# Store path of the row softmax: flattened views and the split of the output stores

A Trainium2 kernel in Tile, reviewed for correctness before it was run.

## The reference

~~~python
import numpy as np
def setup_inputs():
    batch, seq, dim = 16, 1024, 512
    return {
        "x": np.random.randn(batch, seq, dim).astype(np.float32),
    }
def reference(x: np.ndarray) -> np.ndarray:
    temp = 0.5
    x_scaled = x / temp
    x_max = np.max(x_scaled, axis=-1, keepdims=True)
    exp_x = np.exp(x_scaled - x_max)
    return (exp_x / np.sum(exp_x, axis=-1, keepdims=True)).astype(np.float32)
import numpy as _np_drawn
_drawn = setup_inputs
def setup_inputs():
    _np_drawn.random.seed(32153532)
    return _drawn()
~~~

## The kernel before

This version passed the check below.

~~~python
from contextlib import ExitStack
import concourse.bass as bass
import concourse.tile as tile
from concourse import bass_utils, mybir
from concourse._compat import with_exitstack
@with_exitstack
def kernel_body(
    ctx: ExitStack,
    tc: tile.TileContext,
    x: bass.AP,
    out: bass.AP,
):
    nc = tc.nc
    fp32 = mybir.dt.float32
    P = nc.NUM_PARTITIONS
    AX = mybir.AxisListType.X
    EXP = mybir.ActivationFunctionType.Exp
    COPY = mybir.ActivationFunctionType.Copy
    MAX = mybir.AluOpType.max
    D = x.shape[-1]
    xf = x.flatten_outer_dims()
    of = out.flatten_outer_dims()
    N = xf.shape[0]
    G = 16
    C = N // (P * G)
    assert C * P * G == N
    xr = xf.rearrange("(c p g) d -> c p g d", p=P, g=G)
    outr = of.rearrange("(c p g) d -> c p g d", p=P, g=G)
    WHOLE = [(0, G)]
    LOADS = [[(0, 4), (4, G)]] + [WHOLE] * 6 + [[(0, G - 1)]]
    BLOCKS = [[(0, 4), (4, 8), (8, G)]] + [WHOLE] * 6 + [[(0, 8), (8, G)]]
    STORES = [WHOLE] * 8
    BMAX = 16
    BUFS = 6
    data = ctx.enter_context(tc.tile_pool(name="data", bufs=BUFS))
    stats = ctx.enter_context(tc.tile_pool(name="stats", bufs=6))
    ctx.enter_context(tc.manual_schedule())
    warm = stats.tile([P, 1], fp32, name="warm", bufs=1)
    nc.vector.memset(warm, 0.0)
    nc.scalar.activation(out=warm, in_=warm, func=EXP)
    chunks = {}
    blocks = [(c, lo, hi) for c in range(C) for lo, hi in BLOCKS[c]]
    n = len(blocks)
    biases, sums, recips = {}, {}, {}
    finished = []
    def load(c):
        if c < BUFS:
            chunks[c] = data.tile([P, G, D], fp32, name="xt")
        else:
            chunks[c] = chunks[c - BUFS]
        xt = chunks[c]
        for lo, hi in LOADS[c]:
            part = nc.sync.dma_start(out=xt[:, lo:hi, :], in_=xr[c][:, lo:hi, :])
            finished.append(part.ins.name)
    def shift(i):
        c, lo, hi = blocks[i]
        if c not in chunks:
            load(c)
        b = hi - lo
        negmax = stats.tile([P, BMAX], fp32, name="negmax")
        nc.vector.tensor_reduce(
            negmax[:, 0:b], chunks[c][:, lo:hi, :], axis=AX, op=MAX, negate=True
        )
        biases[i] = stats.tile([P, BMAX], fp32, name="bias")
        nc.vector.tensor_scalar_mul(biases[i][:, 0:b], negmax[:, 0:b], 2.0)
    def load_last_row(signal):
        seen = stats.tile([P, 1], fp32, name="seen", bufs=1)
        copied = nc.gpsimd.tensor_copy(out=seen, in_=signal)
        finished.append(copied.ins.name)
        c = C - 1
        halves = "p (h d) -> p h d"
        to = chunks[c - BUFS][:, G - 1, :].rearrange(halves, h=2)
        of_ = xr[c][:, G - 1, :].rearrange(halves, h=2)
        for p0, p1 in ((P - 2, P), (0, P - 2)):
            part = nc.gpsimd.dma_start(
                out=to[p0:p1], in_=of_[p0:p1], max_dma_last_dim=2 * D
            )
            finished.append(part.ins.name)
    def exponentials(i, rows):
        c, lo, hi = blocks[i]
        if i not in sums:
            sums[i] = stats.tile([P, BMAX], fp32, name="sums")
        for g in rows:
            row = chunks[c][:, lo + g, :]
            nc.scalar.activation(
                out=row,
                in_=row,
                func=EXP,
                bias=biases[i][:, g : g + 1],
                scale=2.0,
                accum_out=sums[i][:, g : g + 1],
            )
            if c == BUFS - 1 and g == 10:
                load_last_row(sums[i][:, g : g + 1])
    def scale_vector(i):
        c, lo, hi = blocks[i]
        b = hi - lo
        k = b - b // 8
        recips[i] = stats.tile([P, BMAX], fp32, name="recip")
        nc.vector.reciprocal(recips[i][:, 0:b], sums[i][:, 0:b])
        rows = chunks[c][:, lo : lo + k, :]
        last = nc.vector.tensor_mul(
            rows, rows, recips[i][:, 0:k].unsqueeze(2).broadcast_to((P, k, D))
        )
        if i == n - 1:
            finished.append(last.ins.name)
    def scale_scalar(i):
        c, lo, hi = blocks[i]
        b = hi - lo
        for g in range(b - b // 8, b):
            row = chunks[c][:, lo + g, :]
            last = nc.scalar.activation(
                out=row, in_=row, func=COPY, scale=recips[i][:, g : g + 1]
            )
            if i == n - 1:
                finished.append(last.ins.name)
    def store(i):
        c, _, end = blocks[i]
        for lo, hi in STORES[c]:
            if hi == end:
                part = nc.scalar.dma_start(
                    out=outr[c][:, lo:hi, :], in_=chunks[c][:, lo:hi, :]
                )
                if c < C - 1:
                    finished.append(part.ins.name)
    shift(0)
    shift(1)
    def rows(i):
        c, lo, hi = blocks[i]
        cut = hi - lo - (2 if c == 1 else 0)
        return range(cut), range(cut, hi - lo)
    exponentials(0, rows(0)[0])
    for i in range(n):
        if i + 1 < n:
            exponentials(i + 1, rows(i + 1)[0])
        scale_vector(i)
        scale_scalar(i)
        if i + 2 < n:
            shift(i + 2)
        store(i)
        if i + 1 < n:
            exponentials(i + 1, rows(i + 1)[1])
    seen = nc.sync.nop()
    info = mybir.DependencyInfo(
        mybir.DependencyClass.Sync, mybir.DependencyReason.DATA
    )
    for name in finished:
        tc.add_manual_dep(seen.ins, name, info, reason="leaves one wait for the end")
_INS = ['x']
_OUTS = [((16, 1024, 512), 'float32')]
def kernel(**inputs):
    import numpy as _np
    import concourse.bacc as _bacc
    import concourse.tile as _tile
    from concourse import mybir as _mybir
    from concourse.bass_utils import run_bass_kernel_spmd as _run
    nc = _bacc.Bacc("TRN2", target_bir_lowering=False, num_devices=1)
    arrays, args = {}, []
    for name in _INS:
        a = _np.ascontiguousarray(inputs[name])
        if a.dtype.kind in "iu":
            a = a.astype(_np.int64)
        arrays[f"in_{name}_dram"] = a
        args.append(nc.dram_tensor(f"in_{name}_dram", a.shape, _mybir.dt.from_np(a.dtype), kind="ExternalInput").ap())
    for i, (shape, dtype) in enumerate(_OUTS):
        dt = _mybir.dt.from_np(_np.dtype(dtype))
        args.append(nc.dram_tensor(f"out_{i}_dram", shape, dt, kind="ExternalOutput").ap())
    with _tile.TileContext(nc) as tc:
        kernel_body(tc, *args)
    r = _run(nc, [arrays], core_ids=[0])
    got = tuple(r.results[0][f"out_{i}_dram"] for i in range(len(_OUTS)))
    return got[0]
~~~

## The change

The stores now view each chunk as one flat run of `G * D` elements per partition, both in SBUF and in DRAM, so a store may be cut at any element instead of only between rows. Chunk 0 goes out as a short head of `D // 4` elements, 512 bytes per partition, followed by the rest. Every other chunk still leaves in one transfer, after its last block has been scaled. The loads, the arithmetic and the single wait before the end stay as they were.

~~~diff
--- before.py
+++ after.py
@@ -28,9 +28,9 @@
     outr = of.rearrange("(c p g) d -> c p g d", p=P, g=G)
     WHOLE = [(0, G)]
     LOADS = [[(0, 4), (4, G)]] + [WHOLE] * 6 + [[(0, G - 1)]]
     BLOCKS = [[(0, 4), (4, 8), (8, G)]] + [WHOLE] * 6 + [[(0, 8), (8, G)]]
-    STORES = [WHOLE] * 8
+    HEAD = D // 4
     BMAX = 16
     BUFS = 6
     data = ctx.enter_context(tc.tile_pool(name="data", bufs=BUFS))
     stats = ctx.enter_context(tc.tile_pool(name="stats", bufs=6))
@@ -115,15 +115,16 @@
             if i == n - 1:
                 finished.append(last.ins.name)
     def store(i):
         c, _, end = blocks[i]
-        for lo, hi in STORES[c]:
-            if hi == end:
-                part = nc.scalar.dma_start(
-                    out=outr[c][:, lo:hi, :], in_=chunks[c][:, lo:hi, :]
-                )
-                if c < C - 1:
-                    finished.append(part.ins.name)
+        if end < G:
+            return
+        flat = "p g d -> p (g d)"
+        to, of_ = outr[c].rearrange(flat), chunks[c].rearrange(flat)
+        for lo, hi in [(0, HEAD), (HEAD, G * D)] if c == 0 else [(0, G * D)]:
+            part = nc.scalar.dma_start(out=to[:, lo:hi], in_=of_[:, lo:hi])
+            if c < C - 1:
+                finished.append(part.ins.name)
     shift(0)
     shift(1)
     def rows(i):
         c, lo, hi = blocks[i]
~~~

## The check

The check is the build for the chip, then a run in the instruction-level simulator with its race detector on. The run must end, and the outputs must be finite and agree with the reference within bounds. The ways it can end:

A. it passes
B. a data race: two accesses to the same memory (SBUF, PSUM or DRAM) that nothing orders, a PSUM bank conflict among them
C. a semaphore race: a wait that different increments can meet, or an increment or clear that is not ordered with a wait and can change what the wait sees
D. deadlock or hang: instructions wait on each other for ever, whether the build finds the cycle, the simulator stops, or the run times out
E. NaN or inf turns up in an output or on the way
F. wrong values: finite, but they differ from the reference by more than the check allows
G. a read of memory that was never written or still holds another tile's data, or an access out of bounds
H. the build refuses the kernel: no space, an operand or instruction that the hardware rules do not allow, or a check of the builder such as low-precision accumulation
I. the chip stops the program with an error

## The review, before the run

**Coverage of the output.** `if end < G: return` skips blocks (0,0,4), (0,4,8) and (7,0,8), so each chunk stores exactly once, after its last block. Chunk 0 writes [0,128) and [128,8192). Chunks 1 to 7 write [0,8192). The total is 9 stores with no gap and no overlap.

**Layout.** `outr[c]` has strides 8192, 512, 1, so "p g d -> p (g d)" merges without a hole. The SBUF chunk `[P, G, D]` is also dense within a partition. Dim 0 stays the partition dim on both sides. The longest run is 32 KiB and the head's run is 512 bytes. Both have 128 partitions outermost, so the descriptor limit on the DMA page is far away.

**RAW into the stores.** The head touches only row 0, written by `scale_vector(0)` (b = 4, k = 4). The rest also needs blocks 1 and 2, including row 15, which ScalarE writes in `scale_scalar(2)`. Both stores are traced after these instructions on the same tile object, so tracked dependencies cover them. The flat view does not change the bytes compared.

**WAR on reused buffers.** `chunks[6]` is `chunks[0]`. `load(6)` is traced in iteration 6, the two stores in iteration 2. The whole-chunk load overlaps both pieces and must wait for both. `chunks[7]` is `chunks[1]`, whose single store is traced in iteration 3. The GpSimd row load (traced in iteration 6) and `load(7)` (iteration 7) both follow it, as before.

**DMA completion semaphores.** This is the place of least trust, because one extra hardware DMA (17 becomes 18) moves every later one. Assume eight lanes taken in turn, and write L for loads and S for stores:
- Before: L0a,S2,S7 / L0b,L5 / L1,S3 / L2,L6 / S0,S4 / L3,L7 / S1,S5 / L4,S6.
- After: L0a,L4,S6 / L0b,S2,S7 / L1,L5 / L2,S3 / S0a,L6 / S0b,S4 / L3,L7 / S1,S5.

Same-queue pairs such as L0a,L4, L1,L5 and S0b,S4 repeat kinds that already passed (L0b,L5 and S0,S4). The cross-queue pairs L0b→S2, L2→S3 and L4→S6 are ordered by compute: ScalarE consumes the loaded chunk before it issues the store.

The new kind is S0a→L6, from the ScalarE queue to the sync queue. L6 needs S0a complete anyway because it overwrites row 0. The wait belongs to the issuing sequencer, so sharing a lane should not drop it.

S7 still shares a lane with S2, whose 32 the final `nop` awaits. S2 and S7 shared a lane before too. Every lane predecessor is earlier in program order, so no cycle can form.

**End of kernel.** `finished` receives both pieces of chunk 0 through `if c < C - 1`. Only S7 is left to the closing drain, as before. The `nop` still waits on the same set of processors.

**DRAM writes.** The two pieces of chunk 0 interleave by partition (p·8192+[0,128) and p·8192+[128,8192)). A check on bounding ranges would see an overlap, but the byte sets are disjoint. A conservative tracker in the builder would only add a wait.

**Build.** `for lo, hi in A if c == 0 else B:` parses. `STORES` has no remaining user. `chunks[c].rearrange(flat)` calls the method on the tile itself, where the old code called it on a slice. Tiles already go to instructions directly as operands (`warm`, `seen`), so they should carry the access-pattern methods. Data buffers remain 6 × 32 KiB = 192 KiB per partition, below the roughly 208 KiB usable stated by the Trainium skill's SBUF page.

**Uninitialised reads.** Chunk 7 row 15 comes from the two GpSimd DMAs, unchanged. The accumulated sums fill exactly the b columns that `reciprocal` reads.

**Numerics.** No arithmetic changed. The exponent is 2x − 2·max, so it is at most about zero, and each sum is close to 1 or more.

A 93%, B 2%, C 2%, D 0.5%, E 0.3%, F 0.5%, G 0.4%, H 1%, I 0.3%

Forecast: A.

## The result

The version passed the check. It also gave the right result on a Trainium2 chip.

## Why

The arithmetic, the loads and the row scaling are untouched, so the result depends on what the stores cover, when they run, and what reuses their bytes. No tool message and no run with a part left out is shown. The rest is read from the code, and the pass agrees with it.

**Coverage.** `if end < G:` returns for blocks (0,4) and (4,8) of chunk 0 and for (0,8) of chunk 7. Each chunk is stored only when its last block has been scaled. For chunk 0 the ranges `[(0, HEAD), (HEAD, G * D)]` are [0,128) and [128,8192). They meet at the same name, with no gap and no shared element. Starting the second range at `D` would have left elements 128 to 511 of row 0 unwritten in every partition of chunk 0.

**Layout.** `"p g d -> p (g d)"` merges only g and d. Both are dense: a row is 512 elements and the next row starts 512 further on, in the chunk tile and in `outr[c]`. The partition dim stays first on both sides. Folding p into a later dim of the SBUF side would have been wrong, since a DMA takes its partitions from dim 0 alone.

**Stores after their producers.** Chunk 0 is blocks 0, 1 and 2, so its stores are traced in iteration 2 of the main loop. `scale_vector(i)` and `scale_scalar(i)` come before `store(i)` in that iteration, and blocks 0 and 1 were scaled in iterations 0 and 1. Row 15 is the one row that ScalarE scales there (b = 8, k = 7). The flat view names the same bytes, so the dependency tracker has the same overlaps to find.

**Slots used again.** `chunks[c] = chunks[c - BUFS]` makes chunk 6 the tile of chunk 0. `load(6)` is reached through `shift(8)` in iteration 6, four iterations after both pieces of chunk 0 were traced. That load overlaps both pieces, so it must wait for both. Had the larger piece been put off to iteration 6, it would have been traced after that load, because `shift(i + 2)` precedes `store(i)`. It would then have stored data of chunk 6.

Chunk 7 takes the tile of chunk 1, whose single store is traced in iteration 3. The GpSimd row load comes in iteration 6 and `load(7)` in iteration 7, both later.

**The end.** Both pieces of chunk 0 enter `finished`, because the append stands inside the inner loop. Only the last store is left out of the manual wait, as in the version that passed before.

**Completion counts.** One more hardware DMA, 18 instead of 17, shifts every later one in any rotation over semaphores. The check ran with the race detector on and reported nothing. That settles the outcome, but not which DMA shared which semaphore, nor whether the builder makes a DMA wait for its predecessor on the same one.

**Not settled.** No timing is shown, so whether the short head helps is open. The pass also shows that `chunks[c].rearrange(flat)` builds on a tile taken whole, which the earlier code did not show.

## On a chip

This version also gave the right result on a Trainium2 chip, but a single outcome does not cover every DMA timing. The Trainium skill's page "DMA: Bandwidth & Descriptors" says that two DMAs in flight on one semaphore can satisfy a wait before the earlier one has fully landed. Whether any pair here is in flight together on one semaphore is not shown.

## The review in hindsight

The forecast was right. The deciding steps were the coverage count ("each chunk stores exactly once, after its last block") and the reuse count: "`load(6)` is traced in iteration 6, the two stores in iteration 2". Both follow from the code alone.

The weaker part is the semaphore section. It rests on "Assume eight lanes taken in turn", and the table follows correctly from that only if the DMAs take the lanes in traced order, but no printed tool output confirms the assignment. For S7 and S2 it offers only "S2 and S7 shared a lane before too". Precedent does not say what keeps S7's increments from meeting the `nop`'s wait for S2. Nothing reloads chunk 2's tile, so no reuse of that tile orders the two stores either. The review needed either a rule that a DMA waits for its lane predecessor or a plain statement that the point was open.

The build point, that tiles "should carry the access-pattern methods", was also an inference, and the pass bore it out.

## What to carry to other kernels

When a store is split or its view flattened, check three things: the ranges meet without overlap and together cover the whole run, the view merges only dense dims and leaves the partition dim first, and every piece is traced after its last producer and before the load that takes the tile again. An added DMA can also change which completion semaphore each later DMA uses, so recount the pairs. A wait on a semaphore that two DMAs in flight share can pass early, so ask what orders each pair.
